# A change to a kernel

A Trainium2 kernel in raw Bass. Each change is traced through the code before it is run; then its result is given, and at the end why.

## The inputs

From the reference program:

~~~python
D_MODEL = 1024
BATCH = 1
SEQ = 512
DEPTH = 2
DEC_BATCH = 8
DEC_SEQ = 8
PAST_LEN = 1024
PAGE_SIZE = 128
N_AB = (DEPTH + 1) // 2
N_C = DEPTH // 2
HA = 4
DVA = D_MODEL // (2 * HA)
DQA = DVA // 2
HB = 4
DKB = D_MODEL // (2 * HB)
DVB = DKB
HC = 8
KVC = 2
DHC = D_MODEL // HC
HI = 8
DI = 64
HX = 4
DHX = D_MODEL // HX
N_MEM = 256
D_FF = 256 * ((8 * D_MODEL // 3 + 255) // 256)
CONV_W = 3
ROPE_THETA = 500000.0
ROT_DIV = 4
Q_BLOCK = 128
HGRN_CHUNK = 64
DSA_TOPK_MAX = 256
EPS = 1e-6
AB_SPLITS = (2 * HA * DQA, 2 * HA * DQA, HA * DVA, HB * DKB, HB * DKB, HB * DVB, HB * DVB)
C_SPLITS = (HC * DHC, KVC * DHC, KVC * DHC, HI * DI, DI, HI)
AB_WIDTH = sum(AB_SPLITS)
C_WIDTH = sum(C_SPLITS)
kernel_name = 'hybrid_diffattn_hgrn2_dsa_decode_step'
~~~

The reference program's inputs, by name, type and shape:

~~~text
x_prompt: float32 [1, 512, 1024]
x_sample: float32 [8, 8, 1024]
cache_diff_k: float32 [1, 80, 128, 4, 128]
cache_diff_v: float32 [1, 80, 128, 4, 128]
state_hgrn: float32 [1, 8, 4, 128, 128]
cache_dsa_k: float32 [1, 80, 128, 2, 128]
cache_dsa_v: float32 [1, 80, 128, 2, 128]
cache_dsa_ik: float32 [1, 80, 128, 64]
cache_mem_k: float32 [2, 8, 256, 4, 256]
cache_mem_v: float32 [2, 8, 256, 4, 256]
state_ffn_conv: float32 [2, 8, 2, 2816]
page_table: int32 [8, 8]
mem_prompt: float32 [1, 256, 1024]
norm_mix: float32 [2, 1024]
w_in_ab: float32 [1, 1024, 3584]
diff_lq1: float32 [1, 64]
diff_lk1: float32 [1, 64]
diff_lq2: float32 [1, 64]
diff_lk2: float32 [1, 64]
diff_subln: float32 [1, 128]
hgrn_lb_logits: float32 [2, 512]
hgrn_onorm: float32 [1, 128]
w_out_ab: float32 [1, 1024, 1024]
w_in_c: float32 [1, 1024, 2120]
idx_k_norm: float32 [1, 64]
w_out_c: float32 [1, 1024, 1024]
norm_x: float32 [2, 1024]
norm_mem: float32 [2, 1024]
w_xq: float32 [2, 1024, 1024]
w_xk: float32 [2, 1024, 1024]
w_xv: float32 [2, 1024, 1024]
w_xo: float32 [2, 1024, 1024]
norm_ffn: float32 [2, 1024]
w_ffn_in: float32 [2, 1024, 5632]
conv_ffn_w: float32 [2, 3, 2816]
conv_ffn_b: float32 [2, 2816]
w_ffn_out: float32 [2, 2816, 1024]
norm_final: float32 [1024]
~~~

## The kernel

This version passes the check below. Parts that the changes do not touch are left out, as marked.

~~~python
import math
import numpy as np
import concourse.bass as bass
from concourse import mybir
from contextlib import ExitStack
D = 1024
SEQ = 512
NB, TS = 8, 8
NSAMP = NB * TS
TOK = SEQ + NSAMP
NTILE = 5
PAST, PAGE = 1024, 128
# ... lines 13 to 16 left out
KC = D // 128
# ... lines 18 to 37 left out
        at, n = CONST[name]
# ... lines 39 to 81 left out
        self.who, self.at = [], []
# ... lines 83 to 85 left out
    def add(self, w):
        self.who.append(w)
        self.at.append(self.banks[self.turn % len(self.banks)] if self.banks else None)
        self.turn += 1
        return len(self.who) - 1
# ... lines 91 to 106 left out
        self.eng, self.sem, self.n = eng, sem, 0
# ... lines 108 to 111 left out
def build(nc, A, O):
# ... lines 113 to 117 left out
    AW = 16640
    ctx = ExitStack()
    with ctx:
# ... lines 121 to 123 left out
        def sem(name):
            return ctx.enter_context(nc.semaphore(name))
# ... lines 126 to 132 left out
        def two(name, shape):
            with nc.sbuf_tensor(name, shape, f32) as plain:
# ... lines 135 to 142 left out
        arena, arena_r = two("arena", [128, AW])
        spare, spare_r = two("spare", [128, 3072])
# ... lines 145 to 151 left out
        PS = ctx.enter_context(nc.psum_tensor("PS", [128, 8 * 512], f32))
# ... lines 153 to 179 left out
        def tbank(b):
            return PS[:, 512 * b:512 * b + 512]
# ... lines 182 to 186 left out
        PAIR_OUT = PS[:, 1280:1536]
        def prompt_pair(j):
            return PS[:, 0:1024] if j % 2 else PS[:, 1536:2560]
        ACROSS = tbank(2)
# ... lines 191 to 199 left out
        both_rows = chunks(pairs_of(spare_r[:, 0:KC * 2 * NSAMP]))
        BOTH_C = ((0, 4, pairs_of(oflat_r[:, 2304:2816])), (4, 6, pairs_of(oflat_r[:, 2816:3072])), (6, 8, pairs_of(oflat_r[:, 3648:3904])))
        both_rows_c = chunks(*(v for _, _, v in BOTH_C))
        rows_b = pairs_of(arena_r[:, 14336:14336 + KC * 2 * NSAMP])
        ROWS_AB, ROWS_B, ROWS_C = (both_rows, (2, 4)), (chunks(rows_b), (6, 6)), (both_rows_c, (8, 12))
        def plain(v):
            return v.bitcast(f32)
# ... lines 207 to 215 left out
        mxs, nms, sms, rss = ([stat[:, 32 + 16 * i + 4 * e:36 + 16 * i + 4 * e] for i in range(3)] for e in range(4))
        FH = 12
        FA = 2 * FH * TOK
        P = [region(0, 1088), region(1088, 1088)]
# ... lines 220 to 226 stand in the diff
            "ls": region(1664, 2), "le": region(1668, 2), "ld": region(1672, 1), "lbm": region(1676, 4),
            "lbd": region(1680, 8), "lbe": region(1688, 8), "lbr": region(1696, 4), "lev_in": region(2048, len(LEVELS) * 128),
            "a_qk": region(3328, 5, 1024), "a_v": region(8448, 5, 512), "qT_a": region(11008, 4, TOK),
            "kT_a": region(13312, 4, TOK), "qz_a": region(15616, 8, 4, 32), "KT_a": region(3328, 4, 1024),
# ... lines 231 to 236 left out
            "dsq": region(9216, 4, TOK), "sq": spare[:, 0:1024].rearrange("p (e t) -> p e t", e=2),
            "od": spare[:, 1024:2048].rearrange("p (e t) -> p e t", e=2),
            "osd": gs_t[:, 16:36].rearrange("p (k h) -> p k h", h=4), "ors": gs_t[:, 36:56].rearrange("p (k h) -> p k h", h=4),
            "s0q": spare[:, 2048:3072].rearrange("p (b v) -> p b v", b=8),
# ... lines 241 to 256 left out
            "c_tm": region(3328, 5, 1280), "v_c": region(9728, 5, 256), "kT_c": xflat[:, 0:2 * TOK].rearrange("p (c t) -> p c t", c=2), "qT_c": hT[:, :, :],
# ... lines 258 to 264 left out
        aH, aL = (arena_r[:, at:at + FH * TOK].rearrange("p (c t) -> p c t", t=TOK) for at in (0, FH * TOK))
        def by_chunk(v, n):
            return v.rearrange("p (c t) -> p c t", c=n)
        memH = by_chunk(spare_r[:, 0:2048], 8)
        memL, memR = ([(by_chunk(v[:, 2048:3072], 4), by_chunk(w, 4)) for w in (c[:, 0, 0:1024], a[:, 11008:12032])]
                      for v, c, a in ((spare_r, C_r, arena_r), (spare, C, arena)))
# ... lines 271 to 291 left out
        C_PLACES = [C[:, i, :] for i in range(NC_)] + [spare[:, 0:2048], xflat[:, 0:2048], xflat[:, 2048:4096],
# ... lines 293 to 299 left out
        JOBS_CP = [(i, hp) for hp in range(4) for i in (3, 2, 1, 0)]
# ... lines 301 to 316 left out
        c_free = sem("c_free")
# ... lines 318 to 320 left out
        tr_done = sem("tr_done")
        tr_act = sem("tr_act")
        tr_dve = sem("tr_dve")
# ... lines 324 to 330 left out
        diag_ready = sem("diag_ready")
        y_first, y_early, y_squares, y_bias, y_root, gain_in, y_out = (
            sem(n) for n in ("y_first", "y_early", "y_squares", "y_bias", "y_root", "gain_in", "y_out"))
        LATE = 256
        LAST_PIECES = ((0, LATE, TOK, 0, True), (1, LATE, TOK, 512, True), (0, 0, LATE, 1024, True), (1, 0, LATE, 1024 + LATE, False))
# ... lines 336 to 342 stand in the diff
        kv_in = sem("kv_in")
# ... lines 344 to 352 stand in the diff
                                       "sel_ready", "qs_ready",
                                       "ik_mean", "ik_root", "ikd_ready", "ik_rot", "iq_rot", "iqd_ready", "srelu_used", "x_half", "x_half_copied",
                                       "even_used")}
        q_turned_by, rotated, queries_raw, keys_raw = sem("q_turned_by"), sem("rotated"), sem("queries_raw"), sem("keys_raw")
        own_half, sample_pair = sem("own_half"), sem("sample_pair")
        stored = {}
# ... lines 359 to 370 left out
        def add(name, w, blocks, nk=KC):
            ORDER[name] = [halves(w, cols, nk) for cols in blocks]
            for b in ORDER[name]:
                stream.extend(b)
# ... lines 375 to 424 left out
        LOADS, at = [], 0
# ... lines 426 to 485 left out
        def load_cache(eng, n, part):
            kind, b, first = CL[n]
            at, before = place(n), sharing(n)[:-1]
            def placed():
                if before:
                    eng.wait_ge(c_free, before[-1] + 1)
# ... lines 492 to 587 left out
        def _(pool):
            def rests(a, z):
                for n in range(a, z):
                    pool.wait_ge(hi_done, n + 1)
                    nc.gpsimd.tensor_tensor(slot_view(WL, NW, n), slot_view(W, NW, n), plain(slot_view(WH, NV, n)),
                                            ALU.subtract).then_inc(lo_pool, 1)
            def sample_states():
                vs = L["ib"][:, 4, :].rearrange("p (a e v) -> p a e v", a=2, e=2)
                pool.wait_ge(v_moved, 16)
                pool.wait_ge(handoff["eq_ready"], 1)
                for a in range(2):
                    nc.gpsimd.tensor_tensor(L["Vz"][:, a, :].rearrange("p (b v) -> p b v", b=NB),
                                            vs[:, a, 0, :].unsqueeze(1).to_broadcast([128, NB, 128]),
                                            const("rowmask").unsqueeze(2).to_broadcast([128, NB, 128]), ALU.mult)\
                        .then_inc(handoff["vz_ready"], 1)
                pool.wait_ge(handoff["s0_used"], 1)
                for e in range(H):
                    s0 = L["S0"][:, :, e, :]
                    nc.gpsimd.tensor_tensor(s0, s0, L["edec"][:, e, :].unsqueeze(2).to_broadcast([128, NB, 128]), ALU.mult)\
                        .then_inc(handoff["s_dec"], 1)
                pool.wait_ge(handoff["states"], 1)
                pool.dma_start(O["hgrn_p"].rearrange("h k v -> k h v"), L["SS"][:, 3, :, :]).then_inc(state_out, 16)
                pool.wait_ge(handoff["states"], 2)
# ... lines 611 to 644 left out
            for half in range(2):
# ... lines 646 to 648 left out
                nc.gpsimd.tensor_copy(rows[:, :, 0, :], plain(hH[:, c, SEQ:TOK])).then_inc(sample_pair, 1)
                nc.gpsimd.tensor_copy(rows[:, :, 1, :], plain(xL[:, c, SEQ:TOK])).then_inc(sample_pair, 1)
# ... lines 651 to 700 left out
        def _(pe):
# ... lines 702 to 829 left out
            def turn_rows(src, tiles, owed=None):
                for i in tiles:
                    for e in range(2):
                        tr_unit("D", [(c * 128, src[:, i, (4 * e + c) * 128:(4 * e + c + 1) * 128]) for c in range(4)], owed)
                        owed = None
            def tr_unit(who, pieces, owed=None):
                t = open_tr(who)
                for n, (off, src) in enumerate(pieces):
                    rows, cols = src.shape[0], src.shape[1]
                    ins = tp(t[0:cols, off:off + rows], src, ident[0:rows, 0:rows])
                    if owed and n == 0:
                        ins.then_inc(owed, 1)
                ins.then_inc(tr_done, 1)
# ... lines 843 to 1183 left out
            def cross_and_ffn(l, before):
# ... lines 1185 to 1231 left out
                def xs_scores(b, owed=True):
                    wait_tr(turned[b])
                    for c in range(2):
                        for h in range(H):
# ... lines 1236 to 1238 left out
                            if owed and c == 0 and h == 0:
                                ins.then_inc(c_free, 1)
                    return ins
                def xs_values():
                    for b in range(NB):
# ... lines 1244 to 1249 left out
                        if b < NB - 1:
                            ins.then_inc(c_free, 1)
# ... lines 1252 to 1259 left out
                xp_scores(1, range(H), (c_free,)).then_inc(handoff["p_scores"], 1)
# ... lines 1261 to 1285 left out
                xs_scores(7, owed=False).then_inc(handoff["s_scores"], 1)
# ... lines 1287 to 1295 left out
                xp_values(3, range(0, 2), (c_free,)).then_inc(handoff["x_half"], 1)
# ... lines 1297 to 1320 left out
                for part in range(2):
# ... lines 1322 to 1324 left out
                    project_features(name, aX, "D", whole(lambda k: pe.wait_ge(handoff["rest_done"], done + k + 1)),
# ... lines 1326 to 1373 left out
            def tr_unit2(who, c):
# ... lines 1375 to 1377 left out
                ins.then_inc(tr_done, 1)
            cross_and_ffn(0, "ab_out")
            ready = normed("down01")
            def index_keys():
# ... lines 1382 to 1385 left out
                ins.then_inc(tr_done, 1)
            def project_index():
# ... lines 1388 to 1390 left out
                for n, (wh, wl, k0, nk, _, _) in enumerate(slots_of(ORDER["c_idx"][0])):
# ... lines 1392 to 1401 left out
                    if n in (2, 3):
                        for m in range(2):
# ... lines 1404 to 1407 left out
                            if n == 3:
                                ins.then_inc(tr_done, 1)
# ... lines 1410 to 1431 left out
            def prompt_index(i, heads):
                for h in heads:
                    t, n = open_tr("A"), (i + 1) * 128
                    r = slice(64 * (h % 2), 64 * (h % 2) + 64)
                    mm(t[:, 0:n], iT[r, h // 2, i * 128:i * 128 + 128], ikT[r, 0:n], start=True, stop=True).then_inc(tr_done, 1)
            WHERE = ((0, 512), (512, 1024), (1024, 1088))
            def sample_index(p, owed=None):
                if p > 0:
                    pe.wait_ge(handoff["relu_done"], p)
                s = sreg(0)
                for n, (bb, c) in enumerate(((0, 0), (1, 1), (0, 2), (1, 0), (0, 1), (1, 2))):
# ... lines 1443 to 1445 left out
                    if owed and n == 0:
                        ins.then_inc(owed, 1)
                ins.then_inc(handoff["isc_done"], 1)
            def sum_heads(p):
                pe.wait_ge(handoff["relu_done"], p + 1)
# ... lines 1451 to 1461 left out
            tp(t[0:8, 64:128], L["i_tm"][0:64, 4, 576:584], ident[0:64, 0:64]).then_inc(tr_done, 1)
# ... lines 1463 to 1471 left out
            mm(t[:, 0:64], const("heads", 8), L["iwT"][0:8, :], start=True, stop=True).then_inc(tr_done, 1)
# ... lines 1473 to 1491 left out
            sample_index(2, owed=c_free)
# ... lines 1493 to 1502 left out
            def turn_queries(at, k0):
                if (at, k0) == (0, 2):
                    for i, (c0, rows) in enumerate(COLS):
                        pe.wait_ge(rotated, i // 2 + 1)
                        for g in range(2):
                            tr_unit("A", [(e * 128, L["c_tm"][0:rows, i, (4 * g + e) * 128:(4 * g + e + 1) * 128]) for e in range(4)])
            def turn_new_keys(at, k0):
                if (at, k0) == (0, 2):
                    for i, (c0, rows) in enumerate(COLS):
                        pe.wait_ge(rotated, 4 + i // 4)
                        tr_unit("A", [(e * 128, L["c_tm"][0:rows, i, 1024 + e * 128:1152 + e * 128]) for e in range(2)])
# ... lines 1514 to 1516 left out
            qT, kT, KT, v_tm = L["qT_c"], L["kT_c"], L["KT_c"], L["v_c"]
            jobs = JOBS_CP
            def cp_scores(j):
                i, hp = jobs[j]
# ... lines 1521 to 1523 left out
                for e in range(2):
                    h = 2 * hp + e
                    mm(PROMPT[:, 512 * e:512 * e + n], qT[:, h, i * 128:i * 128 + 128], kT[:, h // 4, 0:n], start=True, stop=False,
                       skip_group_check=True)
                    ins = mm(PROMPT[:, 512 * e:512 * e + n], identb[:, :], L["selp"][i - 1] if i else causalb[:, :], start=False,
                             stop=True, skip_group_check=True)
                ins.then_inc(handoff["p_scores"], 1)
            def cp_probs(j):
# ... lines 1532 to 1549 stand in the diff
            def cs_keys(k, groups, whos):
                for g in groups:
                    for half in range(2):
                        tr_unit(whos[half], [(c * 128, k[:, 4 * half + c, g, :]) for c in range(4)])
            def released():
                pe.drain().then_inc(c_free, 1)
            def cs_scores(p, turned=None):
# ... lines 1557 to 1574 left out
                for e, a, z in bias:
                    r = slice(64 * e, 64 * e + 64)
# ... lines 1577 to 1579 left out
            def cs_probs(p):
                pe.wait_ge(handoff["s_exp"], DS + p + 1)
                for who, pieces in past_units(p, PW[0]):
                    tr_unit(who, pieces)
                return len(tj.who)
            def cs_values():
                v = [cs_cache() for _ in range(2)]
                rows = [(bb, g, slice(64 * bb + 32 * g, 64 * bb + 32 * g + 32)) for bb in range(2) for g in range(2)]
                for c in range(NPAGE):
                    for bb, g, r in rows:
                        ins = mm(out_bank(0)[r, :], PT[:, c, r], v[bb][:, c, g, :], start=c == 0, stop=False, skip_group_check=True)
                        if c == NPAGE - 1 and g == 1:
                            ins.then_inc(c_free, 1)
                for bb, g, r in rows:
                    ins = mm(out_bank(0)[r, :], PT[0:64, 8, r], v_tm[0:64, 4, g * 128:g * 128 + 128], start=False, stop=True,
# ... lines 1595 to 1667 left out
        def _(act):
# ... lines 1669 to 1673 left out
            def ahead(k):
                while S["split"] < min(k, len(stream)):
# ... lines 1676 to 1680 left out
                    fn(slot_view(WH, NV, n), slot_view(W, NW, n), ACT.Copy).then_inc(hi_done, 1)
# ... lines 1682 to 1689 left out
            def barrier(stored=True):
                if S["stores"] and stored:
                    act.wait_ge(stores, 16 * S["stores"])
                S["phase"] += 1
                act.drain().then_inc(phase["act"], 1)
                act.wait_ge(handoff["p_out"], 2 * NB)
                act.wait_ge(phase["dve"], S["phase"])
            def store(dst, src):
                S["stores"] += 1
                act.dma_start(dst, src).then_inc(stores, 16)
# ... lines 1700 to 1709 left out
            def tr(who):
                n = tj.add(who)
                if who != "A":
                    return None
                act.wait_ge(tr_done, n + 1)
                return tbank(tj.at[n])
            def tr_copy(who, out, rows=128, view=None):
                t = tr(who)
                if t is not None:
                    fn(out, t if view is None else view(t), ACT.Copy).then_inc(tr_act, 1)
# ... lines 1720 to 1723 left out
            def residual(name, after=None):
                pj.align(3)
                for b, _ in enumerate(blocks(name)):
# ... lines 1727 to 1736 left out
                    if g < 8:
                        for c in (2 * b, 2 * b + 1):
                            fn(hH[:, c, :], xT[:, c, :], ACT.Copy, scale=gains[:, c, g:g + 1]).then_inc(x_hi, 1)
# ... lines 1740 to 1763 left out
            def memory_highs(l, units):
                for u in units:
                    tr("D")
                    act.wait_ge(tr_dve, tj.count("D", len(tj.who)))
                    fn(mem_high(u), mem_piece(memR[l], u), ACT.Copy).then_inc(handoff["h_hi"], 1)
# ... lines 1769 to 1787 left out
            def copies(name, tiles, dst, scale, before=None, after=None, end=len(stream), halved=False):
                for b, ((a, z), _) in enumerate(zip(dst, blocks(name, end, name == "a_in"), strict=True)):
                    if before:
                        before(b)
                    for i, (c0, rows) in enumerate(tiles):
                        if halved and rows == NSAMP:
                            n = pj.add("D")
                            act.wait_ge(proj_done, pj.uses(n + 1))
                            fn(a(i)[0:rows], bank(n)[0:rows, 0:z], ACT.Copy, scale=scale[0:rows, i:i + 1]).then_inc(own_half, 1)
                            continue
                        for v in banks("A", 1):
                            fn(a(i)[0:rows], v[0:rows, 0:z], ACT.Copy, scale=scale[0:rows, i:i + 1]).then_inc(proj_act, 1)
# ... lines 1800 to 1810 left out
            def first_high(u):
# ... lines 1812 to 1814 left out
                fn(hH[:, 4 * e:4 * e + 4, c0:c0 + rows], xr[:, 4 * e:4 * e + 4, c0:c0 + rows], ACT.Copy).then_inc(h0_hi, 1)
            for u in range(2 * NTILE):
                e, i = u // NTILE, u % NTILE
                c0, rows = COLS[i]
                tr_copy("A", xT[:, 4 * e:4 * e + 4, c0:c0 + rows],
                        view=lambda t: t.rearrange("p (c t) -> p c t", c=4)[:, :, 0:rows])
# ... lines 1821 to 1832 left out
            def rows_known(b):
                if b == 0:
                    act.wait_ge(hrs_ready, 1)
                if b == 2:
                    act.wait_ge(stores, 32)
# ... lines 1838 to 1842 left out
            def beside_a(b):
# ... lines 1844 to 1853 left out
                if b == 0:
                    tr("D"), tr("D")
                    t = tr("A")
                    fn(rs[:, 0:SEQ], t, ACT.Copy, scale=128.0).then_inc(tr_act, 1)
                    t = tr("A")
                    fn(rs[:, SEQ:TOK], t[:, 0:NSAMP], ACT.Copy, scale=128.0).then_inc(tr_act, 1)
# ... lines 1860 to 1987 left out
            for g in range(2):
                n = tj.add("A")
                act.wait_ge(tr_done, n + 1)
                fn(L["s0q"][:, 4 * g:4 * g + 4, :], tbank(tj.at[n]).rearrange("p (b v) -> p b v", b=4), ACT.Copy).then_inc(tr_act, 1)
                if g == 0:
                    act.wait_ge(tr_act, tj.count("A", n + 1))
            act.drain().then_inc(handoff["s0_used"], 1)
# ... lines 1995 to 2006 left out
            def high(k):
# ... lines 2008 to 2010 left out
                act.wait_ge(tr_dve, tj.count("D", len(tj.who)))
                fn(oH[:, 4:8, c0:c0 + rows], L["OB"][:, at:at + 4 * rows].rearrange("p (h t) -> p h t", h=H), ACT.Copy)\
                    .then_inc(handoff["o_hi"], 1)
# ... lines 2014 to 2041 left out
            act.wait_ge(stores, 16 * S["stores"])
# ... lines 2043 to 2045 left out
            def cross_and_ffn(l):
                pj.align(3)
                def xs_keys(b, whos="DADA", between=None):
                    for g in range(4):
                        tr_copy(whos[g], L["xsK" if b % 2 else "mkK"][:, 2 * g:2 * g + 2, :],
                                view=lambda t: t.rearrange("p (c m) -> p c m", c=2))
# ... lines 2052 to 2126 left out
                for part, (a, z) in enumerate(HALF):
                    pj.align(3)
                    for j, _ in enumerate(blocks(f"up{l}{part}")):
# ... lines 2130 to 2138 left out
                        if k >= 2:
                            act.wait_ge(handoff["rest_done"], k - 1)
                        fn(sil[:, k % 2], gc[:, k % 2], ACT.Silu).then_inc(handoff["silu_done"], 1)
                        act.wait_ge(handoff["prod_done"], k + 1)
                        if j == 0 and part == 1:
                            act.wait_ge(w_free, w_down0[l])
                        fn(aH[:, j, :], sil[:, k % 2], ACT.Copy).then_inc(handoff["act_hi"], 1)
                    residual(f"down{l}{part}", conv_rows if part else None)
            def turned_squares(half, i):
                rows = COLS[i][1]
                n = tj.add("D")
                act.wait_ge(tr_done, n + 1)
# ... lines 2151 to 2161 left out
            act.wait_ge(stores, 16 * S["stores"])
# ... lines 2163 to 2167 left out
            for m in range(2):
                fn(L["ikwT"][0:72, 288 * m:288 * m + 288], tr("A")[0:72, 0:288], ACT.Copy).then_inc(tr_act, 1)
# ... lines 2170 to 2173 left out
            for u in range(4):
                tr("D")
                act.wait_ge(tr_dve, tj.count("D", at + u + 1))
                fn(mem_high(u), mem_piece(memR[1], u), ACT.Copy).then_inc(handoff["h_hi"], 1)
# ... lines 2178 to 2184 left out
            for n, (i, (c0, rows)) in zip(units, list(enumerate(COLS))[1:]):
                act.wait_ge(proj_done, pj.uses(n + 1))
                fn(L["i_tm"][0:rows, i, 0:512], bank(n)[0:rows, :], ACT.Copy, scale=hrs[0:rows, i:i + 1]).then_inc(proj_act, 1)
# ... lines 2188 to 2204 left out
            def prompt_index(i, heads):
                for h in heads:
                    k, n = 8 * (i - 1) + h, (i + 1) * 128
                    t = tr("A")
                    if k >= 2:
                        act.wait_ge(handoff["relu_used"], k - 1)
                    fn(L["relup"][:, k % 2, 0:n], t[:, 0:n], ACT.Relu).then_inc(tr_act, 1)
            def sample_index(p):
                act.wait_ge(handoff["isc_done"], p + 1)
                if p >= 2:
                    act.wait_ge(handoff["srelu_used"], p - 1)
                fn(L["relu"][:, p % 2, :], sreg(0)[:, 0:1088], ACT.Relu).then_inc(handoff["relu_done"], 1)
# ... lines 2217 to 2227 left out
            act.wait_ge(handoff["relu_used"], 24)
            act.wait_ge(stores, 16 * S["stores"])
            act.wait_ge(handoff["srelu_used"], NB // 2)
            step(fn(L["iscs"][:, 0:512], sreg(1)[:, 0:512], ACT.Copy))
            fn(L["iscs"][64:128, 512:576], sreg(1)[64:128, 512:576], ACT.Copy).then_inc(handoff["isc_out"], 1)
            tj.use(6, 7)
            pj.align(NBANK, 5)
            for b, _ in enumerate(blocks("c_qkv")):
                for i, (c0, rows) in enumerate(COLS):
                    r = hrs[0:rows, i:i + 1]
                    if rows == NSAMP:
                        n = pj.add("D")
                        act.wait_ge(proj_done, pj.uses(n + 1))
                        if b < 2:
                            fn(L["c_tm"][0:rows, i, 512 * b:512 * b + 512], bank(n)[0:rows], ACT.Copy, scale=r).then_inc(own_half, 1)
                        else:
                            step(fn(L["c_tm"][0:rows, i, 1024:1280], bank(n)[0:rows, 0:256], ACT.Copy, scale=r))
                            fn(L["v_c"][0:rows, i, :], bank(n)[0:rows, 256:512], ACT.Copy, scale=r).then_inc(own_half, 1)
                        continue
                    for v in banks("A", 1):
                        if b < 2:
                            fn(L["c_tm"][0:rows, i, 512 * b:512 * b + 512], v[0:rows], ACT.Copy, scale=r).then_inc(proj_act, 1)
                        else:
                            step(fn(L["c_tm"][0:rows, i, 1024:1280], v[0:rows, 0:256], ACT.Copy, scale=r))
                            fn(L["v_c"][0:rows, i, :], v[0:rows, 256:512], ACT.Copy, scale=r).then_inc(proj_act, 1)
# ... lines 2253 to 2258 left out
            for i, (c0, rows) in enumerate(COLS):
                for g in range(2):
                    tr_copy("A", L["qT_c"][:, 4 * g:4 * g + 4, c0:c0 + rows],
                            view=lambda t: t.rearrange("p (h t) -> p h t", h=4)[:, :, 0:rows])
            act.wait_ge(tr_act, tj.count("A", len(tj.who)))
            fn(L["qs_c"].rearrange("p b g (h q) -> p (g h) b q", h=4), L["qT_c"][:, :, SEQ:TOK].rearrange("p h (b q) -> p h b q", b=NB),
               ACT.Copy).then_inc(handoff["qs_ready"], 1)
# ... lines 2266 to 2270 left out
            store(O["dsa_k_p"].rearrange("(i p) h d -> p i (h d)", p=128), L["c_tm"][:, 0:4, 1024:1280])
            store(O["dsa_k_s"].rearrange("b t h d -> (b t) (h d)"), L["c_tm"][0:64, 4, 1024:1280])
            for i, (c0, rows) in enumerate(COLS):
                tr_copy("A", L["kT_c"][:, :, c0:c0 + rows], view=lambda t: t[:, 0:256].rearrange("p (h t) -> p h t", h=2)[:, :, 0:rows])
# ... lines 2275 to 2280 stand in the diff
            memory_store(1, "v")
            cp_exps = two_exps(128 ** -0.5, lambda j: (JOBS_CP[j][0] + 1) * 128)
            def cp_exp(j):
                act.wait_ge(handoff["p_max"], DP + j + 1)
                cp_exps(j, 1 + j % 2, PROMPT, PW[1 + j % 2]).then_inc(handoff["p_exp"], 1)
# ... lines 2286 to 2293 stand in the diff
            def cs_keys(bb, groups, whos):
# ... lines 2295 to 2300 stand in the diff
            cp_exp(0)
            cs_exp(0)
            for p in range(NB // 2):
                a, more = 4 * p, p + 1 < NB // 2
# ... lines 2305 to 2332 left out
            act.wait_ge(stores, 16 * S["stores"])
# ... lines 2334 to 2341 left out
            act.wait_ge(stores, 16 * S["stores"])
        @block.vector
        def _(dve):
# ... lines 2345 to 2349 left out
            def ahead(k):
                while S["split"] < min(k, len(stream)):
# ... lines 2352 to 2356 left out
                    v_.tensor_tensor(slot_view(WL, NW, n), slot_view(W, NW, n), plain(slot_view(WH, NV, n)), ALU.subtract).then_inc(lo_done, 1)
# ... lines 2358 to 2376 left out
            def barrier():
                S["phase"] += 1
                dve.drain().then_inc(phase["dve"], 1)
                dve.wait_ge(handoff["p_out"], 2 * NB)
                dve.wait_ge(phase["act"], S["phase"])
# ... lines 2382 to 2389 left out
            def tr(who):
                n = tj.add(who)
                if who != "D":
                    return None
                dve.wait_ge(tr_done, n + 1)
                return tbank(tj.at[n])
            def tr_copy(who, out, view=None):
                t = tr(who)
                if t is not None:
                    v_.tensor_copy(out, t if view is None else view(t)).then_inc(tr_dve, 1)
# ... lines 2400 to 2422 left out
            def memory_turned(l, units):
                for u in units:
                    gain = gains[:, 4 * (u % 2):4 * (u % 2) + 4, 4 + l:5 + l].to_broadcast([128, 4, 128])
                    v_.tensor_tensor(mem_piece(memR[l], u), tr("D").rearrange("p (c t) -> p c t", c=4), gain, ALU.mult)\
                        .then_inc(tr_dve, 1)
            def memory_rest(l):
                for u in range(4):
                    S["hi"] += 1
                    dve.wait_ge(handoff["h_hi"], S["hi"])
# ... lines 2432 to 2439 left out
            def residual(name, after=None, late=False):
                pj.align(3)
                for b, _ in enumerate((blocks_late if late else blocks)(name)):
# ... lines 2443 to 2445 left out
                    both = xT[:, 2 * b:2 * b + 2, :]
                    v_.tensor_tensor(both, both, pair(), ALU.add).then_inc(proj_dve, 3)
                    if name in NORMS:
                        g = NORMS[name][0]
                        for c in (2 * b, 2 * b + 1):
                            gain = gains[:, c, g:g + 1]
                            dve.wait_ge(x_hi, 8 * NORM_AT[name] + c + 1)
                            v_.scalar_tensor_tensor(out=xL[:, c, :], in0=xT[:, c, :], scalar=gain, in1=plain(hH[:, c, :]),
                                                    op0=ALU.mult, op1=ALU.subtract).then_inc(x_lo, 1)
                    if after:
                        after(b)
            def first_halves():
                dve.wait_ge(gain_in, 16)
                for i, (c0, rows) in enumerate(COLS):
                    t = tr("D")
                    dve.wait_ge(y_squares, i + 1)
                    v_.tensor_tensor(L["y"][i][0:rows, 0:512], t[0:rows, :], L["gain_row"][0:rows, 0:512], ALU.mult).then_inc(tr_dve, 1)
                v_.tensor_scalar(ms, ss, 1.0 / D, EPS, ALU.mult, ALU.add).then_inc(y_bias, 1)
            def finish_tile(n):
# ... lines 2465 to 2469 left out
                v_.scalar_tensor_tensor(out=y[:, 512:D], in0=t[0:rows, :], scalar=r, in1=L["gain_row"][0:rows, 512:D],
                                        op0=ALU.mult, op1=ALU.mult).then_inc(tr_dve, 1)
                v_.tensor_scalar(y[:, 0:512], y[:, 0:512], r, None, ALU.mult).then_inc(y_scaled, 1)
            def last_block():
                u = [pj.add("D") for _ in range(3)][0]
                both = xT[:, KC - 2:KC, :]
# ... lines 2476 to 2478 left out
                v_.tensor_tensor(both[:, :, LATE:TOK], both[:, :, LATE:TOK], early[:, :, 0:TOK - LATE], ALU.add).then_inc(y_early, 1)
# ... lines 2480 to 2483 left out
                v_.tensor_tensor(both[:, :, 0:LATE], both[:, :, 0:LATE], late, ALU.add).then_inc(proj_dve, 3)
# ... lines 2485 to 2499 left out
            def split_out(hi, lo, s, done):
                step(v_.tensor_copy(hi, s))
                v_.tensor_tensor(lo, s, plain(hi), ALU.subtract).then_inc(done, 1)
# ... lines 2503 to 2509 left out
            dve.wait_ge(tr_dve, 1)
# ... lines 2511 to 2513 left out
            def first_low(u):
                dve.wait_ge(h0_hi, u + 1)
                v_.tensor_tensor(unit(xL, u), unit(xr, u), plain(unit(hH, u)), ALU.subtract).then_inc(h0_lo, 1)
# ... lines 2517 to 2562 left out
            def exponents():
# ... lines 2564 to 2568 left out
                v_.tensor_tensor(L["lbd"][:, 4:8], small[:, 6:10], L["lbm"], ALU.subtract).then_inc(handoff["lam_in"], 1)
# ... lines 2570 to 2587 left out
            for b, _ in enumerate(blocks("a_in", held=True)):
                if b == 2:
                    dve.wait_ge(stores, 32)
# ... lines 2591 to 2602 left out
                if b == 1:
# ... lines 2604 to 2607 left out
                    dve.wait_ge(tr_dve, tj.count("D", len(tj.who)))
# ... lines 2609 to 2799 left out
            v_.tensor_tensor(B, B, HQ, ALU.mult).then_inc(handoff["eq_ready"], 1)
# ... lines 2801 to 2806 left out
            def diff_block(b):
                pj.align(3)
                both = xT[:, 2 * b:2 * b + 2, :]
# ... lines 2810 to 2890 left out
            def cross_and_ffn(l):
                pj.align(3)
                def xs_keys(b, whos="DADA"):
                    for g in range(4):
                        tr_copy(whos[g], L["xsK" if b % 2 else "mkK"][:, 2 * g:2 * g + 2, :],
                                view=lambda t: t.rearrange("p (c m) -> p c m", c=2))
# ... lines 2897 to 2920 left out
                def xs_turned():
# ... lines 2922 to 2928 left out
                    ins.then_inc(tr_dve, 1)
# ... lines 2930 to 2983 left out
                def act_rest(k, j):
                    dve.wait_ge(handoff["act_hi"], k + 1)
                    v_.tensor_tensor(aL[:, j, :], sil[:, k % 2], plain(aH[:, j, :]), ALU.subtract).then_inc(handoff["rest_done"], 1)
                for part, (first_chunk, _) in enumerate(HALF):
                    pj.align(3)
                    for j, _ in enumerate(blocks(f"up{l}{part}")):
                        both = pair()
                        if part == 0 and j == 0:
                            rstd_over_features()
                            dve.wait_ge(tr_dve, tj.count("D", len(tj.who)))
# ... lines 2994 to 2997 left out
                        v_.tensor_tensor(gu[:, k % 2], both, over_features(), ALU.mult).then_inc(proj_dve, 3)
# ... lines 2999 to 3003 left out
                        if k >= 2:
                            dve.wait_ge(handoff["silu_done"], k - 1)
# ... lines 3006 to 3022 left out
                        dve.wait_ge(handoff["silu_done"], k + 1)
                        v_.tensor_tensor(sil[:, k % 2], sil[:, k % 2], up, ALU.mult).then_inc(handoff["prod_done"], 1)
# ... lines 3025 to 3046 left out
            for u in range(4):
                gain = gains[:, 4 * (u % 2):4 * (u % 2) + 4, 5:6].to_broadcast([128, 4, 128])
                v_.tensor_tensor(mem_piece(memR[1], u), tr("D").rearrange("p (c t) -> p c t", c=4), gain, ALU.mult)\
                    .then_inc(tr_dve, 1)
# ... lines 3051 to 3055 left out
            v_.tensor_scalar(i_tm[0:64, 4, 512:584], t[0:64, 288:360], hrs[0:64, 4:5], None, ALU.mult).then_inc(tr_dve, 1)
            dve.wait_ge(tr_dve, tj.count("D", len(tj.who)))
# ... lines 3058 to 3080 left out
            def memory_lows():
                for u in range(4):
                    dve.wait_ge(handoff["h_hi"], S["hi"] + u + 1)
# ... lines 3084 to 3101 left out
            v_.tensor_copy(L["iwT"][0:8, :], t[0:8, 64:128]).then_inc(tr_dve, 1)
# ... lines 3103 to 3108 left out
            ins.then_inc(tr_dve, 1)
# ... lines 3110 to 3115 left out
            ins.then_inc(tr_dve, 1)
# ... lines 3117 to 3119 left out
            for i in range(1, 4):
                n = (i + 1) * 128
                isc = L["iscp"][i - 1]
                for h in range(8):
# ... lines 3124 to 3132 left out
                    ins.then_inc(handoff["relu_used"], 1)
                    dve.wait_ge(handoff["relu_used"], k)
# ... lines 3135 to 3143 left out
            dve.wait_ge(stores, 16 * stored["ik"])
# ... lines 3145 to 3199 left out
            mine, other, both, eq, rank = (L[name] for name in ("tops", "tops_other", "pairs", "eq", "rank"))
            c, near, far = L["cnt"], slice(0, 64), slice(64, 128)
            t = L["top"][:, 0:1]
            step(v_.tensor_copy(other[near], mine[far]))
            v_.tensor_tensor(both[near, 0:255], mine[near, 0:255], other[near, 254::-1], ALU.min)
            v_.tensor_copy(both[near, 255:256], mine[near, 255:256])
            step(v_.tensor_copy(both[near, 256:257], other[near, 255:256]))
            step(v_.tensor_reduce(out=t[near], in_=both[near], axis=AX.X, op=ALU.max))
# ... lines 3208 to 3220 left out
            def cp_max(j):
                dve.wait_ge(handoff["p_scores"], DP + j + 1)
                w = (JOBS_CP[j][0] + 1) * 128
                biased(1 + j % 2, PROMPT.rearrange("p (e s) -> p e s", e=2)[:, :, 0:w], 128 ** -0.5, 2, handoff["p_max"])
            def cp_normal(j):
                dve.wait_ge(handoff["p_exp"], DP + j + 1)
                n, p = 1 + j % 2, PW[1 + j % 2]
                w = (JOBS_CP[j][0] + 1) * 128
                r = rss[n]
                step(v_.reciprocal(r[:, 0:2], sms[n][:, 0:2]))
# ... lines 3231 to 3236 stand in the diff
                half = (slice(None), slice(2 * hp % 4, 2 * hp % 4 + 2), slice(i * 128, i * 128 + 128))
                dve.wait_ge(handoff["p_out"], DP + j + 1)
                split_out(oH[at], oL_c[hp // 2][half], PAIR_OUT.rearrange("p (e q) -> p e q", e=2), handoff["p_copied"])
            def cs_keys(bb, groups, whos, halves=range(2)):
                for g in groups:
                    for half in halves:
                        tr_copy(whos[half], L["KT_c"][:, 2 * bb + g, 512 * half:512 * half + 512])
# ... lines 3244 to 3252 left out
            def cs_turned(p):
                at = (slice(None), slice(None), slice(SEQ + 16 * p, SEQ + 16 * p + 16))
# ... lines 3255 to 3259 left out
                for bb in range(2):
                    for e in range(2):
                        ins = v_.tensor_tensor(v(oL_c[e])[:, bb], s[:, bb, 4 * e:4 * e + 4], plain(v(oH)[:, bb, 4 * e:4 * e + 4]),
                                               ALU.subtract)
                ins.then_inc(tr_dve, 1)
# ... lines 3265 to 3269 left out
            for p in range(NB // 2):
# ... lines 3271 to 3281 left out
                    cp_copy(a - 1)
                past_outs(p)
                cp_normal(a)
                cp_max(a + 1)
# ... lines 3286 to 3293 stand in the diff
                if more:
                    cp_copy(a)
                    cp_max(a + 2)
# ... lines 3297 to 3304 stand in the diff
                if more:
                    cp_copy(a + 1)
                    cp_max(a + 3)
# ... lines 3308 to 3319 stand in the diff
            cp_copy(4 * (NB // 2) - 1)
            pj.align(NBANK, 3)
            tj.use(6, 7)
            residual("c_out")
            cross_and_ffn(1)
# ... lines 3325 to 3339 left out
    arrays, A, O = {}, {}, {}
# ... lines 3341 to 3343 left out
        A[name] = nc.dram_tensor(f"in_{name}", a.shape, mybir.dt.from_np(a.dtype), kind="ExternalInput").ap()
    for name, a in zip(("consts", "levels"), constants()):
        arrays[f"in_{name}"] = a
        A[name] = nc.dram_tensor(f"in_{name}", a.shape, mybir.dt.from_np(a.dtype), kind="ExternalInput").ap()
# ... lines 3348 to 3359 left out
~~~

## The check

Each version is built for the chip and then run in the instruction-level simulator with its race detector on. The run must end, and the outputs must be finite and agree with the reference within bounds. A version can fail by a data race, a semaphore race, a deadlock, NaN or inf, wrong values, a read of memory that it has not written, or a refusal by the build. The simulator fills memory that was never written with NaN and refuses most reads of bytes that still belong to an earlier tile.

## Change 1, to the kernel above

~~~diff
--- before.py
+++ after.py
@@ -220,7 +220,10 @@
         PW = [P[0], spare[:, 0:1024], spare[:, 1024:2048]]
         PT2 = spare[:, 2048:2560].rearrange("p (c q) -> p c q", q=128)
         OSa, OSc, OSx, PX = region(7424, 128), region(16384, 128), spare[:, 2048:2560], spare[:, 2560:3072]
-        PT2C = spare[:, 2048:3072].rearrange("p (c q) -> p c q", q=128)
+        PT2H = spare_r[:, 2048:3072].rearrange("p (c q) -> p c q", q=128)
+        PT2L = arena_r[:, 1088:2112].rearrange("p (c q) -> p c q", q=128)
+        VH = arena_r[:, 11008:12032].rearrange("p (c v) -> p c v", c=4)
+        VL = arena_r[:, 9728:10752].rearrange("p (c v) -> p c v", c=4)
         PT = region(2176, 9, 128)
         L = {
             "x_tok": region(3328, 5, 1024), "diag": region(11008, 5, 128), "grow": region(0, 1024), "srow": region(1024, 128), "lrow": region(1280, 4, 64), "lp": region(1536, 2, 64),
@@ -336,7 +339,7 @@
         FINISHED = (2, 3, 4, 0, 1)
         y_scaled = sem("y_scaled")
         hrs_ready = sem("hrs_ready")
-        phase = {e: sem(f"phase_{e}") for e in ("pe", "act", "dve")}
+        phase = {e: sem(f"phase_{e}") for e in ("act", "dve")}
         dve_step = sem("dve_step")
         act_step = sem("act_step")
         stores = sem("stores")
@@ -344,9 +347,9 @@
         v_moved = sem("v_moved")
         state_out = sem("state_out")
         handoff = {k: sem(k) for k in ("lam_in", "lam_e", "decay_d", "decay_e", "qk_ready", "qk_used", "f_ready", "logf",
-                                       "relu_done", "relu_used", "isc_done", "silu_done", "prod_done", "act_hi", "rest_done", "h_hi", "o_raw", "o_hi",
+                                       "relu_done", "relu_used", "isc_done", "silu_done", "prod_done", "act_hi", "rest_done", "h_hi", "pt_high", "o_hi",
                                        "sq_done", "od_ready", "onorm_done", "gate_done", "wz_ready", "diff_sq", "diff_hi", "diff_lo", "kv_stored",
-                                       "gates", "kd_ready", "eq_ready", "v_ready", "vz_ready", "s0_used", "s_dec", "att_ready", "states",
+                                       "gates", "kd_ready", "eq_ready", "v_ready", "v_split", "vz_ready", "s0_used", "s_dec", "att_ready", "states",
                                        "mem_sq", "mem_mean", "mem_root", "mem_rstd", "isc_out", "rows_added", "q_ready", "qz_ready", "cross_open",
                                        "s_scores", "s_max", "s_exp", "s_probs", "s_out", "s_copied",
                                        "p_scores", "p_max", "p_exp", "p_probs", "p_out", "p_copied", "q_rot", "k_rot", "qz_built",
@@ -1532,18 +1535,23 @@
                 i, hp = jobs[j]
                 pe.wait_ge(handoff["p_probs"], DP + j + 1)
                 for e in range(2):
-                    tr_unit("A", [(c * 128, PW[1 + j % 2][:, e * 512 + c * 128:e * 512 + c * 128 + 128]) for c in range(i + 1)])
+                    tr_unit("D", [(c * 128, PW[1 + j % 2][:, e * 512 + c * 128:e * 512 + c * 128 + 128]) for c in range(i + 1)])
                 return len(tj.who)
             def cp_values(j, turned, owed=False):
                 i, hp = jobs[j]
+                both = PAIR_OUT.rearrange("p (e q) -> p e q", e=2)
+                g = slice(2 * hp // 4 * 128, 2 * hp // 4 * 128 + 128)
+                pe.wait_ge(handoff["pt_high"], 2 * j + 2)
+                if not j:
+                    pe.wait_ge(handoff["v_split"], 2)
+                for c in range(i + 1):
+                    for e, v in enumerate((VH, VL)):
+                        ins = mm(both, v[:, c, g], PT2H[:, c:c + 5:4, :], start=c == 0 and e == 0, stop=False)
+                        if owed and c == 0 and e == 0:
+                            ins.then_inc(c_free, 1)
                 wait_tr(turned)
-                for e in range(2):
-                    g = (2 * hp + e) // 4
-                    for c in range(i + 1):
-                        ins = mm(PAIR_OUT[:, e * 128:e * 128 + 128], v_tm[:, c, g * 128:g * 128 + 128], PT2C[:, 4 * e + c, :],
-                                 start=c == 0, stop=c == i)
-                        if owed and e == 0 and c == 0:
-                            ins.then_inc(c_free, 1)
+                for c in range(i + 1):
+                    ins = mm(both, VH[:, c, g], PT2L[:, c:c + 5:4, :], start=False, stop=c == i)
                 ins.then_inc(handoff["p_out"], 1)
             def cs_cache():
                 return cache().rearrange("p (n g d) -> p n g d", n=8, g=2)
@@ -2275,6 +2283,7 @@
             act.wait_ge(handoff["rows_added"], 3)
             store(O["dsa_v_p"].rearrange("(i p) h d -> p i (h d)", p=128), L["v_c"][:, 0:4, :])
             store(O["dsa_v_s"].rearrange("b t h d -> (b t) (h d)"), L["v_c"][0:64, 4, :])
+            stored["v"] = S["stores"]
             copies("xv1", COLS[0:2], columns("v"), mem_rs, end=first_slot["c_out"])
             act.wait_ge(stores, 16 * S["stores"])
             act.wait_ge(proj_act, pj.count("A", len(pj.who)))
@@ -2286,8 +2295,10 @@
             def cp_turned(j):
                 i, hp = JOBS_CP[j]
                 for e in range(2):
-                    tr_copy("A", PT2C[:, 4 * e:4 * e + i + 1, :],
-                            view=lambda t: t[:, 0:(i + 1) * 128].rearrange("p (c q) -> p c q", c=i + 1))
+                    n = tj.add("D")
+                    act.wait_ge(tr_done, n + 1)
+                    fn(PT2H[:, 4 * e:4 * e + i + 1, :], tbank(tj.at[n])[:, 0:(i + 1) * 128].rearrange("p (c q) -> p c q", c=i + 1),
+                       ACT.Copy).then_inc(handoff["pt_high"], 1)
             def cs_exp(p):
                 act.wait_ge(handoff["s_max"], DS + p + 1)
                 one_exp(128 ** -0.5)(p, 0, sreg(0), PW[0]).then_inc(handoff["s_exp"], 1)
@@ -2295,6 +2306,7 @@
                 for g in groups:
                     for half in range(2):
                         tr_copy(whos[half], L["KT_c"][:, 2 * bb + g, 512 * half:512 * half + 512])
+            fn(VH, L["v_c"][:, 0:4, :], ACT.Copy).then_inc(handoff["v_split"], 1)
             for bb in range(2):
                 cs_keys(bb, range(2), "AA")
             tj.use(5, 6, 7)
@@ -3231,6 +3243,13 @@
                 for e in range(2):
                     ins = v_.tensor_scalar(p[:, 512 * e:512 * e + w], p[:, 512 * e:512 * e + w], r[:, e:e + 1], None, ALU.mult)
                 ins.then_inc(handoff["p_probs"], 1)
+            def cp_low(j):
+                i, hp = JOBS_CP[j]
+                for e in range(2):
+                    t = tr("D")[:, 0:(i + 1) * 128].rearrange("p (c q) -> p c q", c=i + 1)
+                    dve.wait_ge(handoff["pt_high"], 2 * j + e + 1)
+                    v_.tensor_tensor(PT2L[:, 4 * e:4 * e + i + 1, :], t, plain(PT2H[:, 4 * e:4 * e + i + 1, :]), ALU.subtract)\
+                        .then_inc(tr_dve, 1)
             def cp_copy(j):
                 i, hp = JOBS_CP[j]
                 at = (slice(None), slice(2 * hp, 2 * hp + 2), slice(i * 128, i * 128 + 128))
@@ -3286,8 +3305,11 @@
                 if p:
                     ahead(first_slot["c_out"] + p - 1)
                 cs_copy(p)
-                for _ in range(2):
-                    tr("A")
+                if not p:
+                    dve.wait_ge(stores, 16 * stored["v"])
+                    dve.wait_ge(handoff["v_split"], 1)
+                    v_.tensor_tensor(VL, plain(VL), plain(VH), ALU.subtract).then_inc(handoff["v_split"], 1)
+                cp_low(a)
                 if more:
                     cs_keys(1, range(1), "DA")
                 cp_normal(a + 1)
@@ -3297,8 +3319,7 @@
                 else:
                     cp_max(a + 2)
                     cp_copy(a)
-                for _ in range(2):
-                    tr("A")
+                cp_low(a + 1)
                 if more:
                     cs_keys(1, range(1, 2), "DA")
                 cp_normal(a + 2)
@@ -3308,12 +3329,10 @@
                 else:
                     cp_max(a + 3)
                     cp_copy(a + 1)
-                for _ in range(2):
-                    tr("A")
+                cp_low(a + 2)
                 cp_normal(a + 3)
                 cp_copy(a + 2)
-                for _ in range(2):
-                    tr("A")
+                cp_low(a + 3)
                 if more:
                     cs_max(p + 1)
                 cs_turned(p)
~~~

### Trace

1. The hunks, in order.
 - Buffers: `PT2C` goes. `PT2H` takes its bytes (spare 2048:3072) in the `_r` view. `PT2L` is arena 1088:2112, `VH` 11008:12032, `VL` 9728:10752.
 - `phase` loses "pe". `handoff` loses "o_raw" and gains "pt_high" and "v_split".
 - PE: `cp_probs` opens its turns as "D". `cp_values` becomes three products over `VH`, `VL`, `PT2H`, `PT2L`, with 256 columns at once.
 - ACT: `stored["v"]` is recorded, `cp_turned` increments `pt_high`, and one copy fills `VH`.
 - DVE: new `cp_low`; an in-place subtraction makes `VL`; four `cp_low` calls replace the four pairs of `tr("A")`.

2. Names. Does a printed line still use `phase["pe"]` or "o_raw"? Both printed barriers use `phase["act"]`, `phase["dve"]` and `p_out`, and no printed line names "o_raw". A use in the omitted lines cannot be excluded. The semaphore count changes by -2 +2, so it stays level. `PT2C` was read in `cp_values` and written in `cp_turned`, and both are rewritten.

3. Shapes. For i = 3, c = 3, `PT2H[:, 3:8:4, :]` names chunks 3 and 7, which are e = 0 and e = 1. For i = 0, c = 0 it names 0 and 4. `cp_turned` writes `4*e : 4*e+i+1`, so for i = 0 exactly chunks 0 and 4 are written; nothing unwritten is read. `both` is [128, 2, 128] in columns 1280:1536, inside bank 2 (1024:1536). The head group was `(2*hp+e)//4`; for hp = 1 it is 0 for both e, and for hp = 2 it is 1 for both. Thus `2*hp//4` gives one group to the pair, and one stationary `v[:, c, g]` of 128 columns serves both heads.

4. Values. The products add (VH + VL)·PH + VH·PL; only VL·PL is dropped, which is second order in the rounding. `VL` is v minus `VH`, and `PT2L` is the turned bank minus `PT2H`. `start` is set on c = 0, e = 0 alone, and covers all 256 columns; `stop` comes on the last low product. The Trainium skill's PSUM page says that `first_mm` clears written-bits for the whole bank and quadrants. Earlier there were two starts per job in this bank, now there is one, so no new clearing arises.

5. Is `VL` safe over `v_c`? Region 9728 with five tiles of 256 puts tiles 0 to 3 at 9728:10752, exactly `VL`; tile 4 starts at 10752. Later reads of `v_c`: `cs_values` takes `v_tm[0:64, 4, ...]`, tile 4 only. The DMA to `dsa_v_p` reads tiles 0 to 3, and DVE waits `stores` for `16 * stored["v"]`. Could a later store fill that count early? ACT waits `16 * S["stores"]` before `memory_store(1, "v")`, and no printed store lies between, so the count is whole. `stored` is filled while the ACT block is traced, ahead of the vector block, as "ik" is.

6. `VH`. ACT reads `v_c` tiles 0 to 3, which ACT itself wrote with `proj_act`; `act.wait_ge(proj_act, pj.count(...))` stands before it. The target 11008:12032 is also the second half of `memL[1]`/`memR[1]`. Its last PE readers are the memory projections; xv1's banks are copied by ACT after `proj_done`, and the same `proj_act` wait follows. PE finishes matmuls in order, so those reads have ended. DVE then waits `v_split` 1, subtracts, and makes it 2; PE's first `cp_values` waits for 2. Each step of this count has a single producer.

7. `PT2L` at 1088:2112 lies in `P[1]` (1088:2176). `PW` uses `P[0]` and two spare pieces only; `PT` starts at 2176. The phase-C names of lines 258 to 264 are left out, so another tenant there cannot be checked.

8. Counting `pt_high`. Job 0: ACT raises it to 1, then 2; DVE waits 1, then 2; PE waits 2. Job 7: DVE waits 15, 16; PE waits 16. Job 15: 31, 32. These agree.

9. A turned bank has two readers, ACT then DVE. DVE waits `pt_high` 2j+e+1 before its subtraction, so they never read one bank together. PE's reuse goes by the "D" count `tr_dve`, raised after DVE, which already implies ACT's read. While ACT is at e = 1 and DVE at e = 0 the banks differ, as `tj` turns through 5, 6, 7.

10. Overwriting for j+1. ACT and DVE write `PT2H` and `PT2L` only after `tr_done` of j+1. If PE issues `cp_values(j)` before `cp_probs(j+1)`, which single-buffered `PT2C` also needed, that implies the reads of j are over. DVE's read of `PT2H` for j precedes `tr_dve`, on which `wait_tr(turned)` in `cp_values(j)` rests. The loop lines of PE are left out.

11. The first products now run before `wait_tr`. Do they need something it gave? They read `PT2H` (`pt_high`), `VH` and `VL` (`v_split`). For overwriting `PAIR_OUT`, the old `wait_tr` covered ACT's copies, not DVE's `cp_copy(j-1)`; the guard must be elsewhere, and its line is not printed. The `c_free` increment moves to the first matmul, which completes after every earlier matmul.

12. Order of turns. Each `cp_low` stands where `tr("A")` twice stood, so numbering agrees on the three engines. New blocking: DVE stops at `cp_low(a)` until ACT's `cp_turned(a)` is through. ACT needs `tr_done` for a, hence `p_probs(a)`, which `cp_normal(a)` raised earlier, and `cp_max(a + 1)` is also earlier. With `more`, `cp_max(a+2)` always followed `cp_copy(a)`, which needs `cp_turned(a)`; so ACT cannot have put `cp_exp(a+2)` before it.

13. One remaining cycle: with three banks, the second unit of `cs_keys(1, range(1))` reuses a bank of `cp_probs(a)`, now released by DVE after `cs_copy(p)`. It would stick only if PE issued that unit ahead of `cs_values(p)`. That order is in the omitted lines; nothing printed shows it.

14. Legality. DVE's `cp_low` has one PSUM input and one SBUF input, output SBUF. ACT reads PSUM and writes SBUF. All three matmul operands are `_r` views whose writers write through those views. The in-place `VL` subtraction is element by element at identical addresses, with both inputs starting at partition 0.

15. Weighing. No printed line yields a fault. The riskiest new access is `VL` over `v_c`, closed by `dve.wait_ge(stores, 16 * stored["v"])` and the `v_split` wait. Residual risk lies in the unseen tenants of 1088:2112 and in PE's loop order (a deadlock if adverse). The forecast is a pass.

Verdict before the run: it passes the check (chance of passing: 75 in 100).

### Result

The version read memory that it had not written, or went out of bounds.

~~~text
RuntimeError: Attempt to read data for sbuf tensor arena_r (id: 25) accessed memory that's potentially conflicting with
  - arena (line 134, 
~~~

## Trying a fix

The message says that a read through `arena_r` (id 25) met bytes still held by `arena`; line 134 belongs to `arena`, and the rest is cut. `L["v_c"]` is region 9728 with tiles of 256, so tiles 0 to 3 fill 9728:10752. ACT writes them through `L["v_c"]`, likely the plain view as with the other regions. `VL` is the same range of `arena_r`, not written there since ACT's write when DVE runs the changed line with `plain(VL)` as input. `bitcast` alters the dtype, not the tensor, so this input is read under the wrong name. The repair must read v under its writer's name and write only the difference through `VL`. `plain(VH)` and `plain(PT2H)` are read under the names that ACT wrote, so they need no change.

~~~diff
--- before.py
+++ after.py
@@ -3309,5 +3309,5 @@
                     dve.wait_ge(stores, 16 * stored["v"])
                     dve.wait_ge(handoff["v_split"], 1)
-                    v_.tensor_tensor(VL, plain(VL), plain(VH), ALU.subtract).then_inc(handoff["v_split"], 1)
+                    v_.tensor_tensor(VL, L["v_c"][:, 0:4, :], plain(VH), ALU.subtract).then_inc(handoff["v_split"], 1)
                 cp_low(a)
                 if more:
~~~

The input now carries the name under which v was written, has the same shape and addresses, and the output passes the bytes to `arena_r` before PE reads `VL` at `v_split` 2. No count or space changes. The remaining risk is what the early stop hid: an unseen tenant of 1088:2112 or 11008:12032, the guard of `PAIR_OUT`, and the order of turns on PE. That leaves a pass likely but not assured. Chance of passing: 77 in 100.

The patched version passed the check.

The run confirms that the refused read was `plain(VL)`, and the patched version passes the check; it was not run on a chip. The patch quiets the check: DVE subtracts the same bytes, at the same addresses and after the same waits, under the other name. It adds no order, gives up no part of the change, and leaves no like slip in the printed lines. That `L["v_c"]` is a plain view was a guess at the left-out `region`, which the result supports.

## Why change 1 failed

The rule is the check's: the simulator "refuses most reads of bytes that still belong to an earlier tile", and it counts the two names that `two` gives to one piece of memory as two tensors. Before the change, `cp_values` read v through `v_tm`, which is `L["v_c"]`, the name under which ACT had written it.

Checker only: the code gives both reads the same bytes as fp32, after the same `stores` and `v_split` waits. No chip run was made.

The trace in hindsight. Step 14 stopped short at a sentence that holds, though the views are four and not three: "All three matmul operands are `_r` views whose writers write through those views." That was asked of PE's operands alone. For the subtraction, the step checked only "identical addresses" and the start partition, not the tensor under which DVE reads.

Step 5 had the needed fact, that tiles 0 to 3 of `v_c` are "exactly `VL`", but tested only later readers and the store's wait. It took equal bytes for an equal read. The same DVE line reads `VH` properly, since ACT's copy wrote it through `arena_r` first. Asking the same of `VL`, who had written it under that name, gives the failure.

Step 15 then named `VL` over `v_c` the riskiest access and closed it with waits, which settle order but not ownership. Its "No printed line yields a fault" is false, since the subtraction is printed. Step 11 errs on a side point: the `c_free` increment does not move to the first matmul, for it was on the first matmul of `cp_values` before the change too; what is new is that this matmul now stands ahead of `wait_tr(turned)`. The counts in steps 3 and 8 recount correctly.

To carry over. Where a change gives the same bytes a second tensor name, check that each read, the input of an in-place update included, uses the name under which they were last written; a bitcast does not change the name.
